# A change to a kernel

A Trainium2 kernel in Tile. Each change is traced through the code before it is run; then its result is given, and at the end why.

## The inputs

From the reference program:

~~~python
D_MODEL = 1024
BATCH = 1
SEQ = 1024
DEPTH = 1
GLA_HEADS = 4
GLA_DK = D_MODEL // (2 * GLA_HEADS)
GLA_DV = D_MODEL // GLA_HEADS
GLA_RANK = 16
GLA_TAU = 16.0
GLA_CHUNK = 64
MLSTM_HEADS = 4
MLSTM_INNER = D_MODEL
MLSTM_DH = MLSTM_INNER // MLSTM_HEADS
MLSTM_CONV = 4
MLSTM_BLOCK = 4
MLSTM_NBLK = MLSTM_INNER // MLSTM_BLOCK
MLSTM_CHUNK = 64
FOX_HEADS = 8
FOX_DH = D_MODEL // FOX_HEADS
FOX_QBLOCK = 128
N_BRANCH = 3
D_FF = ((8 * D_MODEL // 3 + 255) // 256) * 256
FFN_CONV = 3
EPS = 1e-6
IN_SPLITS = (
    GLA_HEADS * GLA_DK, GLA_HEADS * GLA_DK, GLA_HEADS * GLA_DV, GLA_RANK, GLA_HEADS * GLA_DV,
    MLSTM_INNER, MLSTM_INNER,
    FOX_HEADS * FOX_DH, FOX_HEADS * FOX_DH, FOX_HEADS * FOX_DH, FOX_HEADS, FOX_HEADS * FOX_DH,
    N_BRANCH * D_MODEL,
)
N_IN = sum(IN_SPLITS)
kernel_name = 'hybrid_gla_mlstm_fox_convffn'
_first_inputs = setup_inputs
_narrow_inputs = setup_inputs
~~~

The reference program's inputs, by name, type and shape:

~~~text
x: float32 [1, 1024, 1024]
norm_mix: float32 [1, 1024]
w_in: float32 [1, 1024, 12312]
b_gate: float32 [1, 3, 1024]
gla_w_lr: float32 [1, 16, 512]
gla_b_lr: float32 [1, 512]
gla_norm: float32 [1, 1024]
mlstm_conv_w: float32 [1, 4, 1024]
mlstm_conv_b: float32 [1, 1024]
mlstm_wq: float32 [1, 256, 4, 4]
mlstm_wk: float32 [1, 256, 4, 4]
mlstm_wv: float32 [1, 256, 4, 4]
mlstm_w_i: float32 [1, 3072, 4]
mlstm_b_i: float32 [1, 4]
mlstm_w_f: float32 [1, 3072, 4]
mlstm_b_f: float32 [1, 4]
mlstm_skip: float32 [1, 1024]
mlstm_norm: float32 [1, 1024]
fox_b_f: float32 [1, 8]
w_branch: float32 [1, 3, 1024, 1024]
w_out: float32 [1, 1024, 1024]
norm_ffn: float32 [1, 1024]
ffn_w_up: float32 [1, 1024, 5632]
ffn_conv_w: float32 [1, 3, 5632]
ffn_conv_b: float32 [1, 5632]
ffn_w_down: float32 [1, 2816, 1024]
norm_final: float32 [1024]
~~~

## The kernel

This version passes the check below. Parts that the changes do not touch are left out, as marked.

~~~python
from contextlib import ExitStack
import concourse.bass as bass
import concourse.tile as tile
from concourse import mybir
F32 = mybir.dt.float32
F32R = mybir.dt.float32r
BF16 = mybir.dt.bfloat16
I32 = mybir.dt.int32
AF = mybir.ActivationFunctionType
ALU = mybir.AluOpType
PSUM = bass.MemoryType.PSUM
P = 128
T = 1024
D = 1024
KT = 8
NFF = 22
EPS = 1e-6
BIG = 1e30
COLS = {}
_n = 0
for _name, _count in (
    ("nm", 8), ("nf", 8), ("bg", 24), ("blr", 4), ("gn", 8), ("cw", 32), ("cb", 8),
    ("sk", 8), ("mn", 8), ("fw", 132), ("fb", 44), ("gb", 1), ("fxb", 1),
):
    COLS[_name] = _n
# ... lines 26 to 38 stand in the diff
        self.src, self.xc, self.post, self.name, self.nk = (src1, src2), xc, post, name, nk
        self.done, self.wide, self.acc, self.load = done, wide, acc, load
# ... lines 41 to 66 stand in the diff
            yield prev, 3
        yield j, 6
        if prev is not None:
            yield prev, 4
# ... lines 71 to 78 stand in the diff
            yield j, p
class Kern:
    def __init__(self, ctx, tc, a):
        self.ctx, self.tc, self.nc, self.a = ctx, tc, tc.nc, a
        self.written = set()
        self.const = ctx.enter_context(tc.tile_pool(name="const", bufs=1))
        self.dram = ctx.enter_context(tc.tile_pool(name="dram", bufs=1, space=bass.MemoryType.DRAM))
        self.psa = ctx.enter_context(tc.tile_pool(name="psa", bufs=4, space=PSUM))
        self.psg = ctx.enter_context(tc.tile_pool(name="psg", bufs=4, space=PSUM))
        self.big = ctx.enter_context(tc.tile_pool(name="big", bufs=1, reuse_waits="tile"))
        self.swp = ctx.enter_context(tc.tile_pool(name="swp", bufs=1, reuse_waits="tile"))
        self.raw2 = self.sums = None
    def setup(self):
        c, nc, a = self.const, self.nc, self.a
        cst = c.tile([P, 3, P], F32, name="cst")
        nc.sync.dma_start(out=cst, in_=a["consts"][:, 1:4, :])
        self.mposT, self.mneg, self.m01T = (cst[:, i, :] for i in range(3))
# ... lines 96 to 109 left out
        else:
            self.y_d = self.dram.tile([3, KT, P, T], F32, name="y_d")
        self.g_d = self.dram.tile([24, P, T], F32, name="g_d")
        for n, c in (("z_d", 8), ("gq_d", 4), ("gk_d", 4), ("r_d", 8), ("fq_d", 8), ("fk_d", 8), ("fo_d", 8),
                     ("xc_d", 8), ("gv_d", 8), ("fv_d", 8)):
            setattr(self, n, self.dram.tile([c, P, T], F32, name=n))
# ... lines 116 to 118 left out
        self.f_d = self.dram.tile([NFF, P, T], F32, name="f_d")
        self.glr_d = self.dram.tile([16, T], F32, name="glr_d")
        self.nf_d = self.dram.tile([8, T], F32, name="nf_d")
# ... lines 122 to 126 left out
    def group(self, g, dt, name):
        return self.big.tile([P, 4, 2, 512] if dt is F32R else [P, 4, T], dt, tag=f"g{g}", name=name)
# ... lines 129 to 145 left out
    def stream(self, xc):
# ... lines 147 to 156 left out
        yield from gla(0, 0)
        yield from gla(1, 0)
        self.xms = {}
        for h in range(4):
            def dst(m, h=h):
                if 2 * h + m not in self.xms:
                    self.xms[2 * h + m] = self.mp.tile([P, T], F32, tag="xm", name="xm", bufs=3)
# ... lines 164 to 170 left out
        for h in range(4):
            if h > 1:
                yield from gla(h, 0)
            yield from gla(h, 1)
# ... lines 175 to 184 left out
    def norm(self, x, pool, vec):
        nc = self.nc
        junk = pool.tile([P, D], BF16, tag="xs", name="junk", bufs=4)
# ... lines 188 to 199 left out
    def turn4(self, xs, k):
        ps = self.pa()
        for i, x in enumerate(xs):
            self.tr(ps[:, i * P:(i + 1) * P], x[:, k * P:(k + 1) * P])
        return ps
    def blocks0(self, xs, pool, gain):
        nc = self.nc
        b = {}
        for n, k in enumerate((0, 4, 1, 5, 2, 6, 3, 7)):
            ps = self.turn4(xs, k)
# ... lines 210 to 216 left out
    def put(self, xc, n, i, src, base, eng=None):
        if n not in xc:
            xc[n] = {}
            xc["t", n] = self.group(base[n], F32R, f"x{n}")
        t = xc["t", n][:, i, :, :]
        self.split(src, t[:, 0, :], t[:, 1, :], eng)
        xc[n][i] = (t[:, 0, :], t[:, 1, :])
    def blocks1(self, xs, b, pool, gain, xc, base, qtile, ttile):
        nc = self.nc
        t1, b22 = [], []
        for i in range(4):
            ps = self.turn4(xs, i)
            t = ttile(i)
            nc.vector.scalar_tensor_tensor(out=t, in0=ps, scalar=self.col(gain, i), in1=b[i],
                                           op0=ALU.mult, op1=ALU.subtract)
            t1.append(t)
            self.put(xc, 5, i, t, base)
        yield
        for i in range(4):
            ps = self.turn4(xs, 4 + i)
            q = qtile(i)
            nc.scalar.activation(q, ps, AF.Copy, scale=self.col(gain, 4 + i))
            b22.append(q)
            nc.vector.tensor_tensor(out=t1[i], in0=q, in1=t1[i], op=ALU.subtract)
# ... lines 241 to 251 stand in the diff
            self.put(xc, 4, i, b[4 + i], base)
        yield
    def start(self, pool, xc, stream):
        xs = []
        def load(tt):
            x = pool.tile([P, D], F32, tag="x", name="x", bufs=4)
            self.nc.sync.dma_start(out=x, in_=self.a["x"][tt * P:(tt + 1) * P, :])
            return x
        xs = [load(0)]
        self.ident = self.const.tile([P, P], F32, name="ident")
        self.nc.sync.dma_start(out=self.ident, in_=self.a["consts"][:, 0, :])
        xs += [load(tt) for tt in range(1, 4)]
        self.setup()
        xs = [self.norm(x, pool, i % 2) for i, x in enumerate(xs)]
        b = self.blocks0(xs, pool, "nm")
        xs = [load(tt) for tt in range(4, 8)]
# ... lines 268 to 282 stand in the diff
        wm = pool.tile([P, 8, 40], F32, name="wm")
        nc.sync.dma_start(out=wm, in_=self.a["w_misc"])
        wh = pool.tile([P, 8, 40], F32R, name="wmh")
        wl = pool.tile([P, 8, 40], F32R, name="wml")
        self.split(wm, wh, wl)
        glr = pool.tile([16, T], F32, name="glr")
        z = pool.tile([8, T], F32, name="fxz")
        e = pool.tile([8, T], F32, name="fxe")
        for hf in range(2):
            sl = slice(512 * hf, 512 * hf + 512)
            parts = [(n, 4 * kh) for n, kh in (((1, 0), (2, 1)), ((1, 0), (5, 0), (3, 1)))[hf]]
            ps = self.pa()
            for m, (n, k0) in enumerate(parts):
                for i in range(4):
                    xh, xl = xc[n][i]
                    k = k0 + i
                    first, last = m == 0 and i == 0, m == len(parts) - 1 and i == 3
                    self.mm(ps[0:40, :], wh[:, k, :], xh, first, False)
                    self.mm(ps[0:40, :], wh[:, k, :], xl, False, False)
                    self.mm(ps[0:40, :], wl[:, k, :], xh, False, last)
# ... lines 303 to 307 left out
        nc.vector.tensor_tensor_scan(e, self.ones[0:8, 0:1].broadcast_to([8, T]), z, 0.0,
# ... lines 309 to 317 left out
    def mx_post(self, mp, gx, pre):
# ... lines 319 to 337 left out
        for h in range(4):
# ... lines 339 to 345 left out
            for jj in range(2):
                j = 2 * h + jj
                while ("mx", j) not in self.written:
                    yield
                xm = self.xms.pop(j)
# ... lines 351 to 353 left out
                acc = mp.tile([P, T], F32, tag="acc", name="acc", bufs=2)
                nc.vector.tensor_scalar(acc, xm, self.col("cw", 24 + j), self.col("cb", j),
                                        op0=ALU.mult, op1=ALU.add)
                for tap in range(3):
                    s = 3 - tap
                    nc.vector.scalar_tensor_tensor(
                        out=acc[:, s:], in0=xm[:, :T - s], scalar=self.col("cw", 8 * tap + j),
# ... lines 361 to 376 left out
                for hf in (1, 0):
# ... lines 378 to 387 left out
                    halves.append((ah, al))
                nc.sync.dma_start(out=self.xc_d[j], in_=acc)
                yield
                for hf, (ah, al) in zip((1, 0), halves):
                    for w in range(2):
                        ps = self.pa()
                        for n, (b, x) in enumerate(((bh, ah), (bh, al), (bl, ah))):
# ... lines 395 to 404 left out
                    for n, (w, x) in enumerate(((uh, ah), (uh, al), (ul, ah))):
# ... lines 406 to 408 left out
    def mgate(self, mp, gx, pre, rcols, decb, mw_d):
# ... lines 410 to 468 left out
        for i, x in enumerate((am, em, wa)):
# ... lines 470 to 475 left out
    def mlstm(self, pool, rcols, decb, mw_d):
        nc, a = self.nc, self.a
        N = 32
        qks, vas, mbs, qss, Pms, kws, nums = ({} for _ in range(7))
        state = [None]
        def split2(src, name, bufs, eng=None):
            hi = pool.tile(list(src.shape), F32R, tag=f"{name}h", name=f"{name}h", bufs=bufs)
            lo = pool.tile(list(src.shape), F32R, tag=f"{name}l", name=f"{name}l", bufs=bufs)
# ... lines 484 to 506 left out
        def local(g):
            h, c = divmod(g, 8)
            qk = qks.pop(g)
# ... lines 510 to 523 left out
            nc.vector.scalar_tensor_tensor(out=Pm, in0=ps[:, 0:P], scalar=1.0 / 16.0, in1=mbs.pop(g)[:, 0, :],
                                           op0=ALU.mult, op1=ALU.mult)
            Pms[g] = split2(Pm, "Pm", 2)
        def carry(g):
            h, c = divmod(g, 8)
            vh, vl = vas.pop(g)
            Ph, Pl = Pms.pop(g)
            pi = self.pa()
            terms = []
            if c:
                C, Ch, Cl = state[0]
                qh, ql = qss.pop(g)
# ... lines 536 to 538 left out
            for n, (w, x) in enumerate(terms):
                self.mm(pi[:, 0:258], w, x, n == 0, n == len(terms) - 1)
            if c < 7:
                kh, kl = kws.pop(g)
# ... lines 543 to 559 left out
        def finish(hh):
            h, hf = divmod(hh, 2)
            num = nums.pop(hh)
# ... lines 563 to 599 left out
        for s in range(N + 2):
# ... lines 601 to 607 left out
            if 0 <= s - 2 < N:
                carry(s - 2)
                if (s - 2) % 4 == 3:
                    side.append(finish((s - 2) // 4))
# ... lines 612 to 615 left out
        while side:
            self.tick(side)
            yield
    def tick(self, side):
        for g in list(side):
            if next(g, self) is self:
# ... lines 622 to 624 left out
    def gla(self, pool):
# ... lines 626 to 631 left out
        halves, vs, os_, kms, qxs, kss, kts, ats = ({} for _ in range(8))
        S = pool.tile([P, 256], F32, name="S")
        state = [None]
        def split2(src, name, bufs, eng=None):
            hi = pool.tile(list(src.shape), F32R, tag=f"{name}h", name=f"{name}h", bufs=bufs)
            lo = pool.tile(list(src.shape), F32R, tag=f"{name}l", name=f"{name}l", bufs=bufs)
# ... lines 638 to 675 left out
        def values(hh):
            h, q = divmod(hh, 2)
            vs[hh] = [[pool.tile([P, 2, 256], F32R, tag=f"v{w}", name=f"v{w}", bufs=3) for w in "hl"] for _ in range(2)]
            for i in range(2):
# ... lines 680 to 688 left out
                for n, (vh, vl) in enumerate(vs[hh]):
                    self.split(ps[:, 2 * n:2 * n + 2, :], vh[:, :, sl], vl[:, :, sl])
        def prep(g):
            qi, ki, dec, _ = halves[g // 4]
            c = g % 4
            t0 = slice(c * P, c * P + 64)
            t1 = slice(c * P + 64, (c + 1) * P)
            kms[g] = km = pool.tile([P, P], F32, tag="km", name="km", bufs=2)
            nc.gpsimd.tensor_scalar(km[:, 0:64], ki[:, t0], dec[:, c, 0:1], None, op0=ALU.mult)
            nc.gpsimd.tensor_copy(out=km[:, 64:128], in_=ki[:, t1])
            if g % 8:
                qx = pool.tile([P, P], F32, tag="qx", name="qx", bufs=2)
                nc.gpsimd.tensor_copy(out=qx[:, 0:64], in_=qi[:, t0])
                nc.gpsimd.tensor_scalar(qx[:, 64:128], qi[:, t1], dec[:, c, 0:1], None, op0=ALU.mult)
# ... lines 703 to 706 left out
        def local(g):
            qi, ki, dec, _ = halves[g // 4]
# ... lines 709 to 711 left out
            self.mm(ps[:, 64:128], kms.pop(g), qi[:, c * P + 64:(c + 1) * P], True, True)
            nc.vector.copy_predicated(out=att[g % 2], mask=m01, data=ps[:, 0:128])
            ats[g] = split2(att[g % 2], "att", 2, nc.gpsimd)
            if g % 8 < 7:
                pt = self.pa()[:, 0:P]
                self.tr(pt, kss.pop(g))
                kts[g] = split2(pt, "kt", 2)
        def carry(g):
# ... lines 720 to 723 left out
            ah, al = ats.pop(g)
            terms = [(ah, vh), (ah, vl), (al, vh)]
            if c:
                qh, ql = qxs.pop(g)
                Sh, Sl = state[0]
                terms += [(qh, Sh), (ql, Sh), (qh, Sl)]
            for n, (w, x) in enumerate(terms):
                self.mm(po, w, x, n == 0, n == len(terms) - 1)
            if c < 7:
                pu = self.pa()[:, 0:256]
                kh, kl = kts.pop(g)
                for n, (w, x) in enumerate(((kh, vh), (kh, vl), (kl, vh))):
                    self.mm(pu, w, x, n == 0, n == 2)
                if c == 0:
                    nc.vector.tensor_copy(out=S, in_=pu)
                else:
                    nc.vector.scalar_tensor_tensor(out=S, in0=S, scalar=d12[:, c % 4:c % 4 + 1], in1=pu,
                                                   op0=ALU.mult, op1=ALU.add)
                state[0] = split2(S, "S", 1)
            o = pool.tile([P, 256], F32, tag="o", name="o", bufs=6)
            os_.setdefault(g // 4, []).append(o)
            nc.scalar.copy(out=o, in_=po)
        def finish(hh):
            h, hf = divmod(hh, 2)
            o = os_.pop(hh)
# ... lines 749 to 771 left out
        for _ in prologue(0):
            self.tick(side)
            yield
        while side:
            self.tick(side)
            yield
        for s in range(N + 2):
            if s < N:
                while s // 4 not in halves:
# ... lines 781 to 787 left out
            if 0 <= s - 2 < N:
                g = s - 2
                carry(g)
                if g % 4 == 3:
                    side.append(finish(g // 4))
                if g % 4 == 0 and g // 4 < 7:
                    side.append(values(g // 4 + 1))
            if s % 4 == PRO and s // 4 < 7:
                side.append(prologue(s // 4 + 1))
            self.tick(side)
            yield
        while side:
            self.tick(side)
            yield
    def fox(self, pool):
        nc = self.nc
        sc = float(128 ** -0.5)
        heads, vals, qs_, ogs, Ls, pts, pvs = ({} for _ in range(7))
        def load_k(h):
            self.need(("fk", h))
            nf = pool.tile([P, T], F32, tag="nf", name="nf")
            nc.sync.dma_start(out=nf, in_=self.nf_d[h, :].partition_broadcast(P))
            kh = pool.tile([P, T], F32R, tag="kh", name="kh")
            kl = pool.tile([P, T], F32R, tag="kl", name="kl")
# ... lines 812 to 816 left out
            heads[h] = (nf, kh, kl)
        def load_v(h):
            self.need(("fv", h))
            xs = []
            for q in range(2):
                x = pool.tile([P, 512], F32, tag="fin", name="fv", bufs=1)
                nc.sync.dma_start(out=x, in_=self.fv_d[h][:, 512 * q:512 * q + 512])
                xs.append(x)
# ... lines 825 to 827 left out
            for q, x in enumerate(xs):
# ... lines 829 to 835 left out
        def load_q(u):
# ... lines 837 to 842 left out
            nc.scalar.activation(qh, x, AF.Copy, scale=sc)
            nc.vector.scalar_tensor_tensor(out=ql, in0=x, scalar=sc, in1=qh.bitcast(F32),
                                           op0=ALU.mult, op1=ALU.subtract)
            qs_[u] = (qh, ql)
        def probs(u, g):
            h, p = u
            tb = 2 * p + g
            nf, kh, kl = heads[h]
# ... lines 851 to 855 left out
            nc.gpsimd.tensor_tensor(out=nfm, in0=nf[:, ts_], in1=self.mneg, op=ALU.add)
# ... lines 857 to 859 left out
            last = -3.0e38
            ns = 0
            for s0 in range(0, n, 512):
# ... lines 863 to 870 left out
                if e0 > s0:
                    parts.append((slice(s0, e0), nf[:, s0:e0]))
                if s0 <= tb * P < s1:
                    parts.append((ts_, nfm))
                for dst, add in parts:
                    nc.vector.tensor_tensor_reduce(
                        out=L[:, dst], in0=pl[:, dst.start - s0:dst.stop - s0], in1=add, scale=1.0,
                        scalar=last, op0=ALU.add, op1=ALU.max, accum_out=sm[:, ns:ns + 1])
                    last = sm[:, ns:ns + 1]
                    ns += 1
            w = (tb + 1) * P
            nc.vector.tensor_scalar(sm[:, 4:5], last, -1.0, None, op0=ALU.mult)
# ... lines 883 to 904 left out
        def mix(u, c):
            h, p = u
            vh, vl = vals[h]
            hi, lo = pts.pop((u, c))
# ... lines 909 to 929 left out
        side.append(load_v(0))
# ... lines 931 to 936 left out
        for n, u in enumerate(units):
# ... lines 938 to 940 left out
            steps = max(p + 2, 3)
            for i in range(steps):
                if p == 3 and h < 7:
                    if i == 0:
                        load_k(h + 1)
                    if i == 3:
                        side.append(load_v(h + 1))
                if i <= p:
                    turn(u, i)
                j = i - (steps - p - 1)
                if 0 <= j <= p:
                    mix(u, j)
# ... lines 953 to 958 left out
    def combos(self, n, block, xc, base, order, ytile, ttile, engs):
# ... lines 960 to 966 left out
        for p in order:
            for i in range(n):
# ... lines 969 to 978 left out
                    engs[p].tensor_tensor(out=src, in0=src, in1=b, op=ALU.subtract)
                elif p == 6:
                    b = load(1, i, 1)
                    src = ts[i]
                    engs[p].tensor_tensor(out=src, in0=b, in1=src, op=ALU.subtract)
                elif p == 7:
                    src = load(0, i, 0)
                    engs[p].tensor_tensor(out=src, in0=ts[i], in1=src, op=ALU.subtract)
                else:
                    src = load(1, i, 0)
                    engs[p].tensor_tensor(out=src, in0=src, in1=ts[i], op=ALU.subtract)
                due.append((p, i, src))
                if len(due) > LAG:
                    q, m, t = due.pop(0)
                    self.put(xc, q, m, t, base)
                yield
# ... lines 995 to 1001 stand in the diff
            pool, mg = env["late"], env["mg"]
            j = 2 * p + m
            sl = slice(512 * (1 - hf), 512 * (1 - hf) + 512)
            th = pool.tile([P, 512], F32, tag="gth", name="gth", bufs=2)
            nc.sync.dma_start(out=th, in_=self.g_d[8 * b + j][:, sl])
            if y is not None:
                t = x if (m, hf) == (1, 1) else y
                nc.vector.tensor_tensor(out=t, in0=x, in1=y, op=ALU.add)
                x = t
            o = mg[j // 4][:, j % 4, sl]
            nc.vector.scalar_tensor_tensor(out=th if n else o, in0=th, scalar=1.0, in1=x, op0=ALU.add, op1=ALU.mult)
            if n:
                nc.gpsimd.tensor_tensor(out=o, in0=o, in1=th, op=ALU.add)
        def kept(nm):
            return env["late"].tile([P, 512], F32, tag="s5", name=nm, bufs=4) if nm == "s5" else None
        return Job(a["w_br"][8 * b + 2 * p], a["w_br"][8 * b + 2 * p + 1], xc, post, "br", wide=True, kept=kept)
    def out_job(self, env, p, xc, rows, done):
        nc = self.nc
        def load(job):
            mg = env["mg"]
            for i in range(2):
                rows[2 * p + i] = r = self.raw_tile(job, "x2")
                nc.sync.dma_start(out=r, in_=self.a["x"][(2 * p + i) * P:(2 * p + i + 1) * P, :])
            return [mg[kh][:, :, (2 * p + i) * P:(2 * p + i + 1) * P] for i in range(2) for kh in range(2)]
        def acc(m, hf, b):
            o = rows[2 * p + m][:, 512 * hf:512 * hf + 512]
            nc.vector.scalar_tensor_tensor(out=o, in0=b, scalar=0.5, in1=o, op0=ALU.mult, op1=ALU.add)
        return Job(None, None, xc, None, "wo", wide=True, acc=acc, load=load, done=lambda: done(p))
    def wsplit(self, a, nm):
        hi = self.swp.tile([P, 512], F32R, tag="sh", name=f"{nm}h", bufs=4)
        lo = self.swp.tile([P, 512], F32R, tag="sl", name=f"{nm}l", bufs=4)
        self.split(a, self.like(hi, a), self.like(lo, a))
        return hi, lo
    def like(self, t, a):
# ... lines 1036 to 1044 stand in the diff
            self.mm(bank, wh[:, ks], xh, start and k == 0, False, True)
            self.mm(bank, wh[:, ks], xl, False, False, True)
            self.mm(bank, wl[:, ks], xh, False, k == n - 1, True)
    def raw_tile(self, job, name):
        if job.second:
            return self.raw2.tile([P, T], F32, tag="raw2", name=name, bufs=4)
        return self.swp.tile([P, T], F32, tag="raw", name=name, bufs=4)
    def load_w(self, job):
        if job.load is not None:
            job.raw = job.load(job)
            return
        H = P * job.nk
        raw = []
        for src in job.src:
            r = self.raw_tile(job, f"{job.name}_raw")
            self.nc.sync.dma_start(out=r[:, 0:2 * H] if len(src.shape) == 2 else
                                   r[:, 0:2 * H].rearrange("p (j t) -> p j t", t=P), in_=src)
            raw.append(r)
        job.raw = [raw[i][:, H * k:H * k + H] for i in range(2) for k in range(2)]
    def prep(self, job, p):
        a11, a12, a21, a22 = job.raw
        def comb(t, a, b, op, nm):
            if t is None:
                if job.held is not None:
                    t = job.held.tile([P, 512], F32, tag="S", name=nm, bufs=4)
                else:
                    t = self.swp.tile([P, 512], F32, tag="ws", name=nm, bufs=3)
                t = self.like(t, a11)
            self.nc.gpsimd.tensor_tensor(out=t, in0=a, in1=b, op=op)
            return t
        place = job.sum1 if job.inplace and p != 5 else None
        if p == 1:
            src = a11
        elif p == 2:
            src = a12
        elif p == 4:
            src = a22
        elif p == 5:
            src = job.sum1 = comb(None, a21, a22, ALU.add, "sum1")
        elif p == 6:
            src = job.sum2 = comb(place, job.sum1, a11, ALU.subtract, "sum2")
        elif p == 7:
            src = comb(place, a11, a21, ALU.subtract, "sum3")
        else:
            src = comb(place, a12, job.sum2, ALU.subtract, "sum4")
        job.w[p] = self.wsplit(src, f"w{p}")
    def compute(self, job, p):
        nc, post, acc = self.nc, job.post, job.acc
        x = job.xc[p]
        def bank():
            return self.pa() if job.wide else self.pg()
        def keep(b, nm):
            t = job.kept(nm) if job.kept is not None else None
            if t is None:
                t = self.swp.tile([P, 512], F32, tag="sc", name=nm, bufs=4)
            nc.scalar.copy(out=t, in_=b)
            return t
        if p == 1:
            job.x = self.pg()
        elif p == 5:
            job.z = bank()
        elif p == 2:
# ... lines 1107 to 1113 stand in the diff
            elif p == 6 or p == 3:
                acc(0, 1, b)
            elif p == 5 or p == 7:
                acc(1, 1, b)
            elif p == 4:
                acc(1, 0, b)
        elif p == 1:
            job.s1 = keep(b, "s1")
        elif p == 5:
            job.s5 = keep(b, "s5")
        elif p == 6:
            job.u2 = keep(b, "u2")
        elif p == 2:
            post(0, 0, job.s1, b)
        elif p == 3:
            post(0, 1, job.u2, b)
        elif p == 7:
# ... lines 1131 to 1133 left out
        if p == 4 and job.done is not None:
            job.done()
        for f in job.after.get(p, ()):
            f()
    def gemms(self, seq):
        due = []
        while True:
            while len(due) <= AHEAD:
                nxt = next(seq, None)
                if nxt is None:
                    break
                job, p = nxt
                if job.raw is None:
                    self.load_w(job)
                self.prep(job, p)
                due.append(nxt)
            if not due:
                return
            self.compute(*due.pop(0))
            yield
    def to_tiles(self, outs):
        nc = self.nc
        def post(m, hf, x, y):
            dst = outs(m)[:, 512 * hf:512 * hf + 512]
            if y is None:
# ... lines 1159 to 1162 left out
    def to_dram(self, kinds):
        nc, st = self.nc, self.stp
        def post(m, hf, x, y):
# ... lines 1166 to 1169 left out
            if y is not None:
                nc.vector.tensor_tensor(out=t, in0=x, in1=y, op=ALU.add)
                src = t
            if kind == "raw":
                if y is None:
                    nc.scalar.copy(out=t, in_=x)
            elif kind == "tanh":
                if arg is None:
# ... lines 1178 to 1180 left out
            elif kind == "silu":
                th = t if y is None else x if (m, hf) == (1, 1) else y
# ... lines 1183 to 1186 left out
    def row_norm(self, pool, x, tt):
# ... lines 1188 to 1190 left out
        nc.sync.dma_start(out=self.x2_d[tt], in_=x)
# ... lines 1192 to 1194 left out
    def ffn_jobs(self, xc, tiles, bg):
        nc, a = self.nc, self.a
        def act(j, pool, ua, ug):
            cs = []
            for u, m in ((ua, j), (ug, NFF + j)):
                c = pool().tile([P, T], F32, tag="c", name="c", bufs=3)
                nc.scalar.activation(c, u, AF.Identity, scale=self.col("fw", 88 + m), bias=self.col("fb", m))
                yield
                for tap in range(2):
                    s = 2 - tap
                    nc.vector.scalar_tensor_tensor(out=c[:, s:], in0=u[:, :T - s], scalar=self.col("fw", 44 * tap + m),
                                                   in1=c[:, s:], op0=ALU.mult, op1=ALU.add)
                    yield
                cs.append(c)
            ca, cg = cs
            th = pool().tile([P, T], F32, tag="fth", name="fth", bufs=1)
# ... lines 1211 to 1217 left out
        for j in range(NFF):
# ... lines 1219 to 1223 left out
            def done(j=j, us=us):
                bg.append(act(j, lambda: tiles.pool, us[0], us[1]))
            yield Job(a["w_up"][j], a["w_up"][NFF + j], xc, self.to_tiles(dst), "up", done=done, wide=True)
    def down_job(self, p, k0, nk, acc, wait, xc):
        nc = self.nc
        def add(m, hf, b):
            def run():
                o = acc[2 * p + m][:, 512 * hf:512 * hf + 512]
                nc.vector.tensor_tensor(out=o, in0=o, in1=b, op=ALU.add)
            if 2 * p + m in acc:
                run()
            else:
                assert hf == 0 and m == 0
                wait.append(run)
        src = [self.f_d[k0:k0 + nk, :, (2 * p + m) * P:(2 * p + m + 1) * P].rearrange("j p t -> p j t")
               for m in range(2)]
        return Job(src[0], src[1], xc, None, "dn", nk=nk // 2, wide=True, acc=add)
    def finish(self, pool, x, tt, nfin):
        nc = self.nc
        junk = self.swp.tile([P, D], BF16, tag="ws", name="junk", bufs=3)
        sm = pool.tile([P, 3], F32, tag="fsm", name="fsm", bufs=3)
        nc.scalar.activation(junk, x, AF.Square, accum_out=sm[:, 0:1])
        self.rsqrt(sm[:, 2:3], sm[:, 0:1], 1.0 / D, sm[:, 1:2], 1)
        nc.vector.scalar_tensor_tensor(out=x, in0=x, scalar=sm[:, 2:3], in1=nfin, op0=ALU.mult, op1=ALU.mult)
# ... lines 1248 to 1265 stand in the diff
        stage = ctx.enter_context(ExitStack())
        right = ctx.enter_context(ExitStack())
        left = ctx.enter_context(ExitStack())
        cmb = ctx.enter_context(ExitStack())
        order = (1, 0, 2)
        xc = {}
        env = {}
        rows = {}
        V, G = nc.vector, nc.gpsimd
        def ytile():
            return env["cmb"].tile([P, 512], F32, tag="yb", name="yb", bufs=4)
        def ttile(i):
            return env["cmb"].tile([P, 512], F32, tag=f"T{i}", name="T")
        def wide(jobs):
            for p, j in enumerate(jobs):
                j.second, j.inplace = p > 1, True
            return jobs
        def branch_blocks(b):
            return lambda kh, i, hf: k.y_d[b, 4 * kh + i][:, 512 * (1 - hf):512 * (1 - hf) + 512]
        def dn_blocks(k0, nk):
            return lambda kh, i, hf: a["w_dn"][k0 + kh * (nk // 2) + i][:, 512 * hf:512 * hf + 512]
# ... lines 1287 to 1289 left out
        def sequence():
            ins = list(k.stream(xc))
            gemm = []
            for n, b in enumerate(order):
                x = {}
                jobs = wide([k.merge_job(env, n, b, p, x) for p in range(4)])
                gemm.append((jobs, list(rounds(jobs)), x, branch_blocks(b), {5: V, 6: V, 7: V, 4: V} if n else {5: G, 6: G, 7: G, 4: G}))
            x = {}
            jobs = wide([k.out_job(env, p, x, rows, ready.append) for p in range(4)])
            seq = [(jobs[i], p) for h in ((0, 1), (2, 3)) for p in (1, 2) for i in h]
            seq += list(rounds(jobs, (5, 6)))
            seq += list(rounds(jobs[0:2], (3, 7, 4))) + list(rounds(jobs[2:4], (3, 7, 4)))
            gemm.append((jobs, seq, x, out_blocks, {5: G, 6: G, 7: G, 4: G}))
            bases, m = [], 0
            for _ in gemm:
                bases.append({p: ROLL_BR[(m + i) % 5] for i, p in enumerate(ROUND)})
                m += 7
            def pieces():
# ... lines 1308 to 1319 stand in the diff
                    j.held = env["wide"]
                yield from seq
        def live(seq):
            for job, p in seq:
                if job is not None:
                    yield job, p
        with ExitStack() as top:
            k.stp = stage.enter_context(pool("stp", side="right"))
            stream = k.gemms(live(sequence()))
            with pool("start") as sp:
                k.start(sp, xc, stream)
            rws = top.enter_context(ExitStack())
            rp = rws.enter_context(pool("mrow"))
            rcols = rp.tile([P, 3, 32], F32, name="rcols")
            decb = rp.tile([P, 32], F32, name="decb")
            mw_d = k.dram.tile([8, 4, 2, P], F32, name="mw_d")
            gx = rp.tile([P, 8, 8], F32, name="gx")
            mxs = top.enter_context(ExitStack())
            k.mp = mxs.enter_context(pool("mx"))
            def mixers():
                pg = k.pa()
                yield from k.mx_post(k.mp, gx, pg)
                mxs.close()
                with pool("mg") as mp:
                    yield from k.mgate(mp, gx, pg, rcols, decb, mw_d)
                    yield from k.misc(mp, xc)
                with pool("mh") as hp:
                    yield from k.mlstm(hp, rcols, decb, mw_d)
                rws.close()
                with pool("gla") as gp:
                    yield from k.gla(gp)
# ... lines 1351 to 1363 stand in the diff
            next(stream)
        stage.close()
        late = ctx.enter_context(ExitStack())
        env["late"] = late.enter_context(pool("late", side="right"))
        env["mg"] = [k.group(g, F32, f"mg{g}") for g in (5, 6)]
        for _ in range(3 * 28):
            next(stream)
        late.close()
        lp = right.enter_context(pool("lead", side="right"))
        xc = {}
        bg = []
        class Tiles:
            pool = None
            def __call__(self, j, m):
                if m == 0 and j < LEADS:
                    return lp.tile([P, T], F32, name=f"ua{j}")
                return self.pool.tile([P, T], F32, tag="u", name="u", bufs=4)
        tiles = Tiles()
        chunks, k0 = [], 0
        for nk in DN_CHUNKS:
            chunks.append((k0, nk))
            k0 += nk
        acc, wait, dn = {}, [], {}
        def acc_row(p, i):
            acc[i] = p.tile([P, D], F32, name=f"acc{i}")
            nc.sync.dma_start(out=acc[i], in_=k.x2_d[i])
        def ffn():
            jobs = list(k.ffn_jobs(xc, tiles, bg))
            seqs, parts = [], []
            for c, (k0, nk) in enumerate(chunks):
                last = c == len(chunks) - 1
                x = {}
                ds = [k.down_job(p, k0, nk, acc, wait, x) for p in range(4)]
                ps = ORDER if last else ROUND
                base = {p: ROLL_DN[i] for i, p in enumerate(ps)}
                parts.append(k.combos(nk // 2, dn_blocks(k0, nk), x, base, ps,
                                      lambda: k.swp.tile([P, 512], F32, tag="ws", name="yb", bufs=3),
                                      lambda i: k.swp.tile([P, 512], F32, tag="sc", name="T", bufs=4),
                                      {5: G, 6: G, 7: G, 4: G}))
                if last:
                    for p, j in enumerate(ds):
                        j.second = p % 2 == 1
                        j.done = lambda p=p: dn["done"].extend((2 * p, 2 * p + 1))
                    seqs.append((ds, list(products(ds))))
                else:
                    wide(ds)
                    seqs.append((ds, list(rounds(ds))))
            def pieces():
# ... lines 1412 to 1423 stand in the diff
                        job.held = dn["pool"]
                    yield job, p
        ff = k.gemms(ffn())
        for _ in range(12):
            next(stream)
        cmb.close()
        with pool("oh", side="right") as hp:
            while len(ready) < 2:
                next(stream)
            for tt in range(4):
                k.row_norm(hp, rows[tt], tt)
            next(stream)
            b = k.blocks0([rows[tt] for tt in range(4)], hp, "nf")
            next(stream)
            for p in (1, 2):
                for i in range(4):
                    k.put(xc, p, i, b[i + 4 * (p - 1)], MAP_FF)
            for _ in stream:
                pass
            for tt in range(4, 8):
# ... lines 1444 to 1453 stand in the diff
            for g in list(bg):
                if next(g, bg) is bg:
                    bg.remove(g)
                    counts[0] += 1
        counts = [0]
        with pool("ffn") as fp:
            tiles.pool = fp
            while counts[0] < NFF:
                if counts[0] == LEADS and lp is not None:
                    right.close()
                    lp = None
                    k.raw2 = right.enter_context(pool("dnr", side="right"))
                    for i in (0, 2, 4):
                        acc_row(k.raw2, i)
                next(stream)
                for _ in range(4 if counts[0] + len(bg) == NFF else 1):
                    background()
        with pool("dn2") as ep:
            dn["pool"] = ep
            dn["done"] = []
            nfin = ep.tile([P, D], F32, name="nfin")
            for i in (6, 1, 3, 5, 7):
                acc_row(ep, i)
            for f in wait:
                f()
            nc.sync.dma_start(out=nfin, in_=a["norm_final"].partition_broadcast(P))
            for _ in stream:
                if dn["done"]:
                    i = dn["done"].pop(0)
                    k.finish(ep, acc[i], i, nfin)
            for i in dn["done"]:
                k.finish(ep, acc[i], i, nfin)
class Lazy:
    def __init__(self, make):
        self.make, self.gen = make, None
    def __next__(self):
        if self.gen is None:
            self.gen = self.make()
        return next(self.gen)
def layout(inputs):
    import numpy as np
    g = {n: np.asarray(v) for n, v in inputs.items()}
# ... lines 1496 to 1500 left out
    def fm(c0):
        units.append(kmajor(win[:, c0:c0 + P], 8))
# ... lines 1503 to 1528 left out
    def put(name, v, i=0):
        v = v.reshape(-1, P)
        cols[:, COLS[name] + i:COLS[name] + i + v.shape[0]] = v.T
    put("nm", g["norm_mix"][0])
    put("nf", g["norm_ffn"][0])
    put("bg", g["b_gate"][0].reshape(-1))
    put("blr", g["gla_b_lr"][0])
    put("gn", g["gla_norm"][0])
    for t in range(4):
        put("cw", g["mlstm_conv_w"][0, t], 8 * t)
    put("cb", g["mlstm_conv_b"][0])
    put("sk", g["mlstm_skip"][0])
    put("mn", g["mlstm_norm"][0])
    for t in range(3):
        put("fw", g["ffn_conv_w"][0, t], 44 * t)
    put("fb", g["ffn_conv_b"][0])
# ... lines 1545 to 1550 left out
    up = np.tril(np.ones((P, P), bool), -1)
    consts[:, 0, :] = np.eye(P, dtype=f)
    consts[:, 1, :][up] = BIG
    consts[:, 2, :][up.T] = -BIG
# ... lines 1555 to 1572 left out
def kernel(**inputs):
    import numpy as np
    import concourse.bacc as bacc
    from concourse.bass_utils import run_bass_kernel_spmd
# ... lines 1577 to 1582 left out
    args["out"] = nc.dram_tensor("out_0", (T, D), F32, kind="ExternalOutput").ap()
# ... lines 1584 to 1586 left out
    return r.results[0]["out_0"].reshape(1, T, D)
~~~

## The check

Each version is built for the chip and then run in the instruction-level simulator with its race detector on. The run must end, and the outputs must be finite and agree with the reference within bounds. A version can fail by a data race, a semaphore race, a deadlock, NaN or inf, wrong values, a read of memory that it has not written, or a refusal by the build. The simulator fills memory that was never written with NaN and refuses most reads of bytes that still belong to an earlier tile. Tile gives a tile its slot at its first write; tiles of one tag take their slots in the order in which the code first writes them, while other ready work may be reordered; a deadlock over slots is found when the kernel is built.

## Change 1, to the kernel above

~~~diff
--- before.py
+++ after.py
@@ -26,13 +26,13 @@
     _n += _count
 NCOLS = _n
 U_MX, U_MZ, U_GLA, U_FOX, U_GATE = 0, 8, 16, 40, 72
-MAP_IN = {1: 0, 5: 1, 6: 2, 2: 3, 7: 4, 3: 5, 4: 6}
-MAP_FF = {1: 3, 2: 4, 5: 0, 6: 1, 7: 2, 3: 5, 4: 6}
+MAP_IN = {1: 0, 2: 1, 5: 2, 6: 3, 3: 4, 7: 5, 4: 6}
+MAP_FF = {1: 3, 2: 4, 5: 0, 6: 1, 3: 2, 7: 5, 4: 6}
 ORDER = (1, 5, 6, 2, 7, 3, 4)
 ROUND = (1, 2, 5, 6, 3, 7, 4)
 LAG = 1
 ROLL_BR = (0, 1, 2, 3, 4)
-ROLL_DN = (3, 0, 1, 4, 2, 5, 6)
+ROLL_DN = (3, 4, 0, 1, 2, 5, 6)
 DN_CHUNKS = (8, 8, 6)
 class Job:
     def __init__(self, src1, src2, xc, post, name, nk=4, done=None, wide=False, acc=None, load=None, kept=None):
@@ -41,26 +41,10 @@
         self.kept = kept
         self.raw, self.w, self.after = None, {}, {}
         self.second, self.held, self.inplace, self.sum1 = False, None, False, None
-def products(jobs, lead=0):
+def products(jobs, lead=0, tail=0):
+    yield from rounds(jobs[:lead])
     prev = None
-    head = []
-    for n, j in enumerate(jobs):
-        if n < lead:
-            head.append(j)
-            yield j, 1
-            yield j, 2
-            if n < lead - 1:
-                continue
-            for i, h in enumerate(head):
-                yield h, 5
-                if i:
-                    yield head[i - 1], 3
-                yield h, 6
-                if i:
-                    yield head[i - 1], 4
-                yield h, 7
-            prev = j
-            continue
+    for j in jobs[lead:len(jobs) - tail]:
         yield j, 1
         yield j, 5
         if prev is not None:
@@ -71,8 +55,16 @@
         yield j, 2
         yield j, 7
         prev = j
+    if not tail:
+        yield prev, 3
+        yield prev, 4
+        return
+    last = list(rounds(jobs[len(jobs) - tail:]))
+    yield last[0]
     yield prev, 3
+    yield last[1]
     yield prev, 4
+    yield from last[2:]
 def rounds(jobs, ps=ROUND):
     for p in ps:
         for j in jobs:
@@ -241,11 +233,11 @@
             self.put(xc, 6, i, t1[i], base)
         yield
         for i in range(4):
+            self.put(xc, 3, i, b22[i], base)
+        yield
+        for i in range(4):
             nc.gpsimd.tensor_tensor(out=b[i], in0=t1[i], in1=b[i], op=ALU.subtract)
             self.put(xc, 7, i, b[i], base)
-        yield
-        for i in range(4):
-            self.put(xc, 3, i, b22[i], base)
         yield
         for i in range(4):
             nc.gpsimd.tensor_tensor(out=b[4 + i], in0=b[4 + i], in1=t1[i], op=ALU.subtract)
@@ -268,15 +260,16 @@
         for i in range(4):
             self.put(xc, 1, i, b[i], MAP_IN)
         next(stream)
+        next(stream)
         xs = [self.norm(x, pool, i % 2) for i, x in enumerate(xs)]
         for i in range(4):
             self.put(xc, 2, i, b[4 + i], MAP_IN, self.nc.gpsimd if i < 2 else None)
-        for _ in range(3):
+        for _ in range(2):
             next(stream)
-        for n, _ in enumerate(self.blocks1(xs, b, pool, "nm", xc, MAP_IN,
+        for _ in self.blocks1(xs, b, pool, "nm", xc, MAP_IN,
                                            lambda i: pool.tile([P, 512], F32, tag=f"q{i}", name=f"b22_{i}"),
-                                           lambda i: pool.tile([P, 512], F32, tag="xs", name="t1", bufs=4))):
-            for _ in range(1 if n < 2 else 2):
+                                           lambda i: pool.tile([P, 512], F32, tag="xs", name="t1", bufs=4)):
+            for _ in range(2):
                 next(stream)
     def misc(self, pool, xc):
         nc = self.nc
@@ -995,7 +988,6 @@
         while due:
             q, m, t = due.pop(0)
             self.put(xc, q, m, t, base)
-            yield
     def merge_job(self, env, n, b, p, xc):
         nc, a = self.nc, self.a
         def post(m, hf, x, y):
@@ -1036,9 +1028,9 @@
         if len(a.shape) == 2:
             return t[:, 0:a.shape[1]]
         return t[:, 0:a.shape[1] * a.shape[2]].rearrange("p (j t) -> p j t", t=a.shape[2])
-    def prod(self, bank, w, x, start):
+    def prod(self, bank, w, x, start, nk):
         wh, wl = w
-        n = len(x)
+        n = nk
         for k in range(n):
             ks = slice(k * P, (k + 1) * P)
             xh, xl = x[k]
@@ -1107,7 +1099,7 @@
             job.y = bank()
         b = {1: "x", 6: "x", 7: "x", 4: "x", 5: "z", 3: "z", 2: "y"}[p]
         b = getattr(job, b)
-        self.prod(b, job.w.pop(p), x, p in (1, 5, 2))
+        self.prod(b, job.w.pop(p), x, p in (1, 5, 2), job.nk)
         if acc is not None:
             if p == 1 or p == 2:
                 acc(0, 0, b)
@@ -1248,18 +1240,16 @@
         nc.sync.dma_start(out=self.a["out"][tt * P:(tt + 1) * P, :], in_=x)
 LEADS = 2
 PRO = 1
-RATE = 10
+RATE = 4
 MLX = 3
 NX = 110
 AHEAD = 2
+TAIL = 2
 def body(tc, stop=None, **a):
     def pool(name, side=None, **kw):
         return tc.tile_pool(name=name, bufs=1, side=side, reuse_waits="tile", **kw)
     def after(job, p, f):
         job.after.setdefault(p, []).append(f)
-    def steps(gen, n):
-        for _ in range(n):
-            next(gen, None)
     with ExitStack() as ctx:
         k = Kern(ctx, tc, a)
         nc = k.nc
@@ -1308,12 +1298,16 @@
                 for (jobs, seq, x, blocks, engs), base in zip(gemm, bases):
                     yield from k.combos(4, blocks, x, base, ROUND, ytile, ttile, engs)
             gen = pieces()
-            for p in ORDER:
-                after(ins[-1], p, lambda: steps(gen, 2))
-            for g in gemm:
-                for n, (job, p) in enumerate(g[1]):
-                    after(job, p, lambda c=2 if g is gemm[0] and n < 6 else 1: steps(gen, c))
-            yield from products(ins, LEADS)
+            made = [0]
+            def more(free):
+                for _ in range(2 if "cmb" in env else 0):
+                    if made[0] < 4 * free + LAG and next(gen, gen) is not gen:
+                        made[0] += 1
+            for n, (job, p) in enumerate(rounds(ins[-TAIL:])):
+                after(job, p, lambda n=n: more(min(5, (n + 1) // TAIL)))
+            for n, (job, p) in enumerate(q for g in gemm for q in g[1]):
+                after(job, p, lambda n=n: more(5 + (n + 1) // 4))
+            yield from products(ins, LEADS, TAIL)
             yield None, 0
             for jobs, seq, x, blocks, engs in gemm:
                 for j in jobs:
@@ -1351,13 +1345,12 @@
                 with pool("fox") as fp:
                     yield from k.fox(fp)
             mix = mixers()
-            for n in range(12, 12 + 7 * 45):
+            n = 14
+            while next(mix, mix) is not mix:
+                if n >= NX and n % RATE == RATE - 1:
+                    next(mix, None)
                 next(stream)
-                next(mix, None)
-                if n >= NX and n % RATE == RATE - 1 or n >= 300:
-                    next(mix, None)
-            for _ in mix:
-                pass
+                n += 1
         env["wide"] = k.raw2 = left.enter_context(pool("wide"))
         env["cmb"] = cmb.enter_context(pool("cmb"))
         while ("g", 23) not in k.written:
@@ -1412,12 +1405,19 @@
                 for g in parts:
                     yield from g
             gen = pieces()
-            for p in ORDER:
-                after(jobs[-1], p, lambda: steps(gen, 2))
-            for n, (ds, seq) in enumerate(seqs):
-                for m, (job, p) in enumerate(seq):
-                    after(job, p, lambda c=2 if n == 0 and m < 14 else 1: steps(gen, c))
-            yield from products(jobs, LEADS)
+            made = [0]
+            per = [nk // 2 for _, nk in chunks for _ in range(7)]
+            def more(free):
+                for _ in range(2):
+                    if made[0] < sum(per[:free]) + LAG and next(gen, gen) is not gen:
+                        made[0] += 1
+            for n, (job, p) in enumerate(rounds(jobs[-TAIL:])):
+                after(job, p, lambda n=n: more((n + 1) // TAIL))
+            for n, (job, p) in enumerate(q for ds, seq in seqs[:-1] for q in seq):
+                after(job, p, lambda n=n: more(7 + (n + 1) // 4))
+            for job, p in seqs[-1][1]:
+                after(job, p, lambda: more(99))
+            yield from products(jobs, LEADS, TAIL)
             for ds, seq in seqs:
                 for job, p in seq:
                     if p not in (1, 2):
@@ -1444,10 +1444,11 @@
                 k.row_norm(hp, rows[tt], tt)
             for _ in range(2 * LEADS):
                 next(ff)
-            for _ in k.blocks1([rows[tt] for tt in range(4, 8)], b, hp, "nf", xc, MAP_FF,
+            for n, _ in enumerate(k.blocks1([rows[tt] for tt in range(4, 8)], b, hp, "nf", xc, MAP_FF,
                                lambda i: k.swp.tile([P, 512], F32, tag="sc", name="b22", bufs=4),
-                               lambda i: env["wide"].tile([P, 512], F32, tag="S", name="t1", bufs=4)):
-                pass
+                               lambda i: env["wide"].tile([P, 512], F32, tag="S", name="t1", bufs=4))):
+                for _ in range(LEADS if n < 3 else 0):
+                    next(ff)
         left.close()
         stream = ff
         def background():
~~~

### Trace

1. Hunks in order.
- `MAP_IN`, `MAP_FF` and `ROLL_DN` renumber which `g{n}` tag of `big` holds each product's operand.
- `products` gains `tail`: the first `lead` and last `tail` jobs run as `rounds`.
- `blocks1` puts product 3 before 7.
- `start` runs 2 + 2 + 5·2 = 14 stream steps.
- `combos` drops the yield in its final flush.
- `prod` takes `nk`.
- `RATE` becomes 4 and `TAIL` is 2.
- The hooks become `more(free)` in `sequence` and in `ffn`.
- The mixer loop starts at n = 14.
- The FFN `blocks1` loop interleaves two `next(ff)` for n < 3.

2. Start. The lead order is 1,1,2,2,5,5,6,6,3,3,7,7,4,4. `blocks1` yields after 5, 6, 3, 7 and 4, with two steps each. Each `job.xc[p]` exists before its step, and 14 items match `n = 14`.

3. PSUM in the tail for jobs that are not wide: pool `psg` has 4 banks. At `last[0]` the previous job's x and z and the new x0 make 3. After `prev, 4` there are x0, x1, y0, y1. Each y is released by its post, and z0, z1 take those banks. The peak is 4, so it fits.

4. Tag `raw` (4 buffers) in the tail: prev holds 2, j0 holds 2, and j1 is loaded before `prev, 4` reads prev's a22. j1's first raw takes the one released by `prev, 3`. Its second waits for the split of prev's a22. That split needs only an `sh`/`sl` slot, behind j1's product 1, which reads the first raw. No cycle is found.

5. `more` in `sequence`. With LAG 1, `made` = M means M−1 puts, and without the flush yield this also holds across pieces. The limit `4 * free + LAG` gives 4·free puts. Piece 5 reuses g0 after items 0..3, where free = 6. In the out piece, n = 87 lets piece 26 (g1) be written while items 88 and 89 still read piece 21 (g1). Those two are already prepared by `AHEAD` and do not depend on piece 26, so the write only waits. Here `ttile` is the `cmb` pool's own `T{i}`, apart from `sc`.

6. Does the stream overrun before the mixers end? `job.held = env["wide"]` would then fail. The mixers' step count lies in lines left out, so this cannot be settled.

7. FFN `blocks1`: n < 3 gives products 5, 6 and 3. These post only m = 0, whose tile comes from `lp`, so `tiles.pool` being None is not touched. On `sc` (4 buffers), s5_0 and s5_1 are live, then b22_0..3 are wanted. b22_0 is released by `self.put(xc, 3, 0, ...)`, which depends only on b22_0 and a free g2. That ready work may run ahead of the waiting b22_2. It is tight, but not a cycle.

8. FFN tail hooks. Here `ttile` is `k.swp.tile([P, 512], F32, tag="sc", name="T", bufs=4)`. The up jobs have `kept` None, so `keep` also uses `tag="sc"` with 4 buffers. Do the T tiles meet the tail's s5 and u2? The last two jobs run 1,1,2,2,5,5,6,6,3,3,7,7,4,4, and `per` starts with seven 4s. By hand:
- n=0: free 0, limit 1, made 1.
- n=1: free 1, limit 5, made 3. n=2: made 5.
- n=3: free 2, limit 9, made 7.
- n=4 (j0 product 5): made 9. The ninth item is product 5, i=0, so T0 is written.
- n=5 (j1 product 5): free 3, limit 13, made 11, so T1 and T2.
- n=6 (j0 product 6): made 13, so T3.

The middle of `combos` is partly omitted. Still, product 6 does `src = ts[i]` and updates it, so T must be written at product 5.

9. First writes on `sc` in code order: s1_0, s1_1 (released by the product 2 posts), s5_0, T0, s5_1, T1, T2, u2_0, T3, u2_1. Slots after T1: s5_0, T0, s5_1, T1. All four are taken, so T2 needs a release.

10. Can s5_0 be released? No product 5, 6, 2 or 3 branch reads it: the printed posts use s1 and u2. It is combined with x at product 7 or later. Product 7 of j0 accumulates into bank x, which `job.u2 = keep(b, "u2")` must first have copied out. That copy writes u2_0, which comes after T2 in the tag's order. So T2 waits for s5_0, s5_0 for product 7, product 7 for u2_0, and u2_0 for T2. Even out of that order, u2_0 finds no slot. s5_1 has the same chain through u2_1.

11. Can T0 or T1 be released? T0 is still read at combos products 7 and 4. The combos sources live in `ws` (3 buffers). Product 7's put goes to g5 (`ROLL_DN` and `MAP_FF` both 5), which the up jobs' xc[7] holds until both tail jobs run product 7. Four product 7 sources must pass through three `ws` slots before product 4 reads T0. That needs the put, hence tail product 7, hence u2_0. The cycle is closed here too.

12. Why did the old order escape? Its hooks hung on the last job alone in `ORDER` 1,5,6,2,7,3,4, two steps each. T0 came only after that job's product 7, when s5 was done and only u2 remained. After product 3, T2 and T3 found free slots. The change moves T0..T2 in front of u2 while two s5 tiles are live.

13. Weighing. Reordering of ready work cannot help, because every release leads back to u2_0. The wait is on slots, so the build should find it, ahead of any numeric effect. The mixer count of step 6 stays open but has no printed evidence against it. The forecast is a deadlock over tag `sc` in the FFN tail.

Verdict before the run: it deadlocks (chance of passing: 7 in 100).

### Result

The version deadlocked.

~~~text
DeadlockException: Deadlock detected!
Tile dn_raw_22669 (needed by I-22670, InstDMACopy from kernel.py::1052) is waiting for a slot of tag 'raw2' of pool 'dnr' (bufs=4); all of that tag's slots are held by dn_raw_21973, dn_raw_21975, dn_raw_22015, dn_raw_22017.
Tile dn_raw_21897 (needed by I-21898, InstDMACopy from kernel.py::1052) is waiting for a slot of tag 'raw' of pool 'swp' (bufs=4); all of that tag's slots are held by up_raw_21439, up_raw_21441, up_raw_21486, up_raw_21488.
Tile T_21710 (needed by I-21711, InstDMACopy from kernel.py::971) is waiting for a slot of tag 'sc' of pool 'swp' (bufs=4); all of that tag's slots are held by T_21672, T_21702, s5_21664, s5_21698.
Tile sum4_21716 (needed by I-21717, InstTensorTensor from kernel.py::1065) is waiting for a slot of tag 'ws' of pool 'swp' (bufs=3); all of that tag's slots are held by sum2_21645, sum2_21679, yb_21708.
If the tiles on a line above must be live at the same time, raise bufs= for their tag or give some of them another tag.
  line 1585, in kernel: with tile.TileContext(nc) as tc:
~~~

## Trying a fix

Steps 8 to 10 found it: `T_21710` is T2, and T0, T1 and both s5 tiles (`T_21672`, `T_21702`, `s5_21664`, `s5_21698`) fill `sc`. The repair must keep T0 out until both tail jobs have posted product 7, hook n=11; no extra space is needed.

~~~diff
--- before.py
+++ after.py
@@ -1408,10 +1408,10 @@
             made = [0]
             per = [nk // 2 for _, nk in chunks for _ in range(7)]
-            def more(free):
+            def more(free, top=99):
                 for _ in range(2):
-                    if made[0] < sum(per[:free]) + LAG and next(gen, gen) is not gen:
+                    if made[0] < min(top, sum(per[:free]) + LAG) and next(gen, gen) is not gen:
                         made[0] += 1
             for n, (job, p) in enumerate(rounds(jobs[-TAIL:])):
-                after(job, p, lambda n=n: more((n + 1) // TAIL))
+                after(job, p, lambda n=n: more((n + 1) // TAIL, 99 if n >= 6 * TAIL - 1 else sum(per[:2])))
             for n, (job, p) in enumerate(q for ds, seq in seqs[:-1] for q in seq):
                 after(job, p, lambda n=n: more(7 + (n + 1) // 4))
~~~

Eight items use only `yb`; T0 now follows the last `keep`, so `s5` and `u2` drain without it. Hooks 11 to 13 bring `made` to 14, and each down hook adds two, enough for every product. The eighth `yb` holds a `ws` slot until its later-coded put, which depends only on g4 and can run early. That reordering, and a later fault hidden so far, are the main risks; success is more likely than not. Chance of passing: 72 in 100.

The patched version passed the check.

The run confirms that the patched version builds and agrees with the reference in the simulator; it was not run on a chip. The patch cures the fault. The try's "must keep T0 out until both tail jobs have posted product 7, hook n=11" is too strong: the last `keep` of the tail is at n=7, and no run tried a hook between. The try's "Eight items use only `yb`" rests on lines of `combos` that are left out. Given up are the combos items from the ninth on at hooks 4 to 10: items 9 to 19, in the third to fifth groups, during tail products 5, 6 and 3, and items 20 and 21, the last of the fifth group and the first of the sixth, at n=10.

## Why change 1 failed

The rule comes from the code: tiles of one tag are first written in code order, and `T`, `s5` and `u2` share `sc`. A T placed ahead of a `u2` must find a slot that does not wait for that `u2`; for T2 neither `s5` tile is such a slot, since each job's product 7 adds into its bank x after its own `keep(b, "u2")`, and both `u2` tiles come after T2 in the tag's order. Before change 1 the hooks sat on the last job alone, two steps each, so T0 came after its product 7.

On a chip. The build stops while the instructions are being ordered, so no program exists and nothing reaches a chip.

The trace in hindsight. The forecast of a deadlock over `sc` was right. Steps 8 to 10 decided it: `made` 1, 3, 5, 7, 9, 11 recounts correctly.

The trace left out a second ring, which the message shows: `sum4_21716` waits on `ws`, where `yb_21708` holds a slot. That `yb` is likely the operand paired with the waiting T, and sum3 for product 7 is prepared after sum4. With the T tiles coded after every sum of the tail, this ring is gone as well.

Step 8 rested on left-out lines of `combos` for a T written at product 5; the message supports it. Step 10 rested on the left-out post of product 7 for the first read of `s5`; the message shows only that both s5 tiles still hold their slots. The doubt in step 6 is settled by the run that passed, as are the open questions of fit in steps 4, 5 and 7.

To carry over. When hooks are moved earlier so that a producer overlaps the last jobs, list in code order the first writes of every tag the two share, and check that some holder can be released without the first tile that finds no slot, in that tag or another, and without any tile queued behind it.
